# A change to a kernel

A Trainium2 kernel in raw Bass for eight cores. Each change is traced through the code before it is run; then its result is given, and at the end why.

## The inputs

From the reference program:

~~~python
D_MODEL = 1024
BATCH = 16
SEQ = 2048
DEPTH = 1
Q_BLOCK = 128
SB_HEADS = 16
SB_HEAD_DIM = 64
SB_WIDTH = SB_HEADS * SB_HEAD_DIM
CV_WIDTH = D_MODEL
CV_KERNEL = 31
LN_EPS = 1e-5
DEEPNORM_ALPHA = (2.0 * DEPTH) ** 0.25
DEEPNORM_BETA = (8.0 * DEPTH) ** -0.25
SPLIT_SIZES = (SB_WIDTH, SB_WIDTH, SB_WIDTH, SB_WIDTH, CV_WIDTH, CV_WIDTH, CV_WIDTH, D_MODEL, D_MODEL)
IN_WIDTH = sum(SPLIT_SIZES)
SPLIT_POINTS = tuple(int(i) for i in np.cumsum(SPLIT_SIZES)[:-1])
def setup_inputs(seed: int = 0) -> dict:
    key = jax.random.key(seed)
    ks = jax.random.split(key, 14)
    n = lambda kk, shape: jax.random.normal(kk, shape, dtype=jnp.float32)
    x = n(ks[0], (BATCH, SEQ, D_MODEL))
    ln_in_g = 1.0 + 0.02 * n(ks[1], (D_MODEL,))
    ln_in_b = 0.02 * n(ks[2], (D_MODEL,))
    w_in = n(ks[3], (DEPTH, D_MODEL, IN_WIDTH)) * D_MODEL ** -0.5
    w_sb_proj = n(ks[4], (DEPTH, SB_WIDTH, D_MODEL)) * (SB_WIDTH ** -0.5) * DEEPNORM_BETA
    conv_w = n(ks[5], (DEPTH, CV_KERNEL, CV_WIDTH)) * CV_KERNEL ** -0.5
    conv_b = 0.02 * n(ks[6], (DEPTH, CV_WIDTH))
    conv_ln_g = 1.0 + 0.02 * n(ks[7], (DEPTH, CV_WIDTH))
    conv_ln_b = 0.02 * n(ks[8], (DEPTH, CV_WIDTH))
    w_cv_proj = n(ks[9], (DEPTH, CV_WIDTH, D_MODEL)) * (CV_WIDTH ** -0.5) * DEEPNORM_BETA
    w_out = n(ks[10], (DEPTH, D_MODEL, D_MODEL)) * (D_MODEL ** -0.5) * DEEPNORM_BETA
    ln_post_g = 1.0 + 0.02 * n(ks[11], (DEPTH, D_MODEL))
    ln_post_b = 0.02 * n(ks[12], (DEPTH, D_MODEL))
    return {"x": x, "ln_in_g": ln_in_g, "ln_in_b": ln_in_b, "w_in": w_in,
            "w_sb_proj": w_sb_proj, "conv_w": conv_w, "conv_b": conv_b,
            "conv_ln_g": conv_ln_g, "conv_ln_b": conv_ln_b, "w_cv_proj": w_cv_proj,
            "w_out": w_out, "ln_post_g": ln_post_g, "ln_post_b": ln_post_b}
~~~

## The kernel

This version passes the check below. Parts that the changes do not touch are left out, as marked.

~~~python
import numpy as np
from contextlib import ExitStack
import concourse.bass as bass
import concourse.mybir as mybir
from concourse.bass_utils import run_bass_kernel_spmd
F32 = mybir.dt.float32
BF16 = mybir.dt.bfloat16
AF = mybir.ActivationFunctionType
ALU = mybir.AluOpType
S = 2048
D = 1024
NB = 16
NCH = 8
# ... lines 14 to 17 left out
def rev_free(ap):
    a = [list(d) for d in ap.ap]
    step, n = a[-1]
# ... lines 21 to 26 stand in the diff
LAG_T, LAG_PV = 4, 5
ITEMS = [(c, qb, hh) for c in range(NCH) for qb in range(NB) for hh in range(2)]
NI = len(ITEMS)
PROJ = [(gi, t4) for gi in range(3) for t4 in range(4)]
W_SEQ = 88
PAIRS = [(c, t4) for c in range(NCH) for t4 in range(4)]
# ... lines 33 to 46 left out
        for c, g4 in PAIRS:
            tiles.append(((s, "v", c, g4), "A" if (c + g4) % 2 == 0 else "D", c))
        for gi, t4 in PROJ:
# ... lines 50 to 54 left out
        for c, t4 in PAIRS:
            tiles.append(((s, "sg", c, t4), "A", 32 + 2 * c))
# ... lines 57 to 60 left out
                    tiles.append(((s, "uv", c + 1, t4), "D", 50 + 2 * c))
# ... lines 62 to 64 left out
                    tiles.append(((s, "cv", c, t4), "A", None))
        for c, t4 in PAIRS:
            tiles.append(((s, "zz", c, t4), "A", 64 + c))
        for c, t4 in PAIRS:
            tiles.append(((s, "pg", c, t4), "A", 72 + 2 * c))
            tiles.append(((s, "py", c, t4), "D", 73 + 2 * c))
        for tb in range(NB):
# ... lines 72 to 74 left out
ACC, OUT, EVA, EVD, W_LAST = {}, {}, {}, {}, {}
for key_, eng_, w_ in tile_plan():
    ACC[key_] = len(ACC) + 1
    OUT[key_] = eng_
    if eng_ == "A" or key_[1] == "z":
        EVA[key_] = len(EVA) + 1
    if eng_ == "D":
        EVD[key_] = len(EVD) + 1
    if w_ is not None:
        W_LAST[key_[0] * W_SEQ + w_] = ACC[key_]
EV = {"A": EVA, "D": EVD}
GRP_END, QK_END = [], []
# ... lines 87 to 94 stand in the diff
    ln_in_g = nc.dram_tensor("ln_in_g", [D], F32, kind="ExternalInput").ap()
    ln_in_b = nc.dram_tensor("ln_in_b", [D], F32, kind="ExternalInput").ap()
    w_in = nc.dram_tensor("w_in", [D, 9 * D], F32, kind="ExternalInput").ap()
# ... lines 98 to 101 left out
    cln_b = nc.dram_tensor("conv_ln_b", [D], F32, kind="ExternalInput").ap()
    w_cv = nc.dram_tensor("w_cv_proj", [D, D], F32, kind="ExternalInput").ap()
    w_out = nc.dram_tensor("w_out", [D, D], F32, kind="ExternalInput").ap()
# ... lines 105 to 110 stand in the diff
            return E(nc.sbuf_tensor(name, shape, dt))
# ... lines 112 to 122 stand in the diff
        ws = [sb("ws%d" % i, [128, NCH * 128], BF16) for i in range(NWS)]
        sg = [sb("sg%d" % i, [128, 512], F32) for i in range(2)]
        st6 = [sb("st6_%d" % i, [128, 12], F32) for i in range(10)]
# ... lines 126 to 132 stand in the diff
                return U[:, off // 2: off // 2 + nelem]
            return U[:, off // 2: off // 2 + 2 * nelem].bitcast(F32)
        lg = [E(nc.psum_tensor("lg%d" % i, [128, 1024], F32)) for i in range(2)]
        pt = [E(nc.psum_tensor("pt%d" % i, [128, 1024], BF16)) for i in range(2)]
        po = [E(nc.psum_tensor("po%d" % i, [128, 512], F32)) for i in range(2)]
        PP = [lg[0][:, 0:512], lg[0][:, 512:1024], lg[1][:, 0:512], lg[1][:, 512:1024],
              po[0][:, :], po[1][:, :]]
        hT3 = hT[:, :].rearrange("p (c t) -> p c t", c=NCH)
        vrev3 = R1[:, :].rearrange("p (b f) -> p b f", b=NB)
        m1T3 = R1[:, :].rearrange("p (c t) -> p c t", c=NCH)
# ... lines 143 to 151 stand in the diff
        xts = [uview(i * 4096, 1024, F32) for i in range(NXT)]
        t1s = [uview(20480 + i * 4096, 1024, F32) for i in range(NT1)]
        hbs = [uview(36864 + i * 2048, 1024, BF16) for i in range(NHB)]
        g_in = uview(43008, 1024, F32)
        b_in = uview(47104, 1024, F32)
        qT = [uview(i * 4096, S, BF16) for i in range(2)]
        kT = [uview(8192 + i * 4096, S, BF16) for i in range(2)]
        szT = [uview(16384 + i * 4096, S, BF16) for i in range(2)]
# ... lines 160 to 173 stand in the diff
        fxt = [uview(49152 + i * 4096, 1024, F32) for i in range(FXT)]
        ft1 = [R1[:, i * 2048:(i + 1) * 2048].bitcast(F32) for i in range(8)] + \
              [R2[:, i * 2048:(i + 1) * 2048].bitcast(F32) for i in range(8)]
# ... lines 177 to 181 left out
        s_iota = sem("s_iota")
        s_const = sem("s_const")
        s_ident = sem("s_ident")
        s_cwld = sem("s_cwld")
        s_cvld = sem("s_cvld")
        s_cwps = sem("s_cwps")
        s_x = [sem("s_x%d" % i) for i in range(NXT)]
        s_gb = sem("s_gb")
        s_bns = sem("s_bns")
        s_mv = sem("s_mv")
        s_sqrt = sem("s_sqrt")
# ... lines 193 to 198 left out
        s_ht = sem("s_ht")
        s_w = [sem("s_w%d" % i) for i in range(NWS)]
# ... lines 201 to 207 stand in the diff
        s_qk = sem("s_qk")
        s_sig = sem("s_sig")
# ... lines 210 to 212 left out
        s_wT = sem("s_wT")
        s_pv = sem("s_pv")
# ... lines 215 to 223 stand in the diff
        s_var = sem("s_var")
        s_vsq = sem("s_vsq")
        s_rs6 = sem("s_rs6")
        s_z0 = sem("s_z0")
        s_z1 = sem("s_z1")
# ... lines 229 to 235 stand in the diff
        s_fmv = sem("s_fmv")
        s_fsq = sem("s_fsq")
# ... lines 238 to 252 left out
        def barrier(e, k):
            e.drain().then_inc(s_bar, 1)
            e.wait_ge(s_bar, 5 * k)
# ... lines 256 to 275 left out
        def w_load(e, i):
            if i >= NWS:
                e.wait_ge(s_acc, W_LAST[i - NWS])
            e.dma_start(out=ws3[i % NWS], in_=w_spec(i).rearrange("(k p) n -> p k n", p=128)).then_inc(s_w[i % NWS], 16)
# ... lines 280 to 282 left out
        def sp_prog(e):
# ... lines 284 to 287 left out
            for s in range(NSEQ):
                bk = 1 + 8 * s
                e.dma_start(out=g_in, in_=ln_in_g.partition_broadcast(128)).then_inc(s_gb, 16)
                e.dma_start(out=b_in, in_=ln_in_b.partition_broadcast(128)).then_inc(s_gb, 16)
                for tb in range(NB):
                    g = s * NB + tb
                    if g >= NXT:
# ... lines 295 to 302 stand in the diff
                    if k < NB:
                        g = s * NB + k
# ... lines 305 to 308 left out
                    if 0 <= k - 14 < NB:
                        tb = k - 14
                        e.wait_ge(s_f2ab, s * NB + tb + 1)
                        e.dma_start(out=y_d[s, tb * 128:(tb + 1) * 128, :], in_=ft1[tb]).then_inc(s_y, 16)
                e.wait_ge(s_y, 16 * NB * (s + 1))
                barrier(e, bk + 8)
# ... lines 315 to 323 stand in the diff
                bk = 1 + 8 * s
                w0 = W_SEQ * s
                e.wait_ge(s_gb, 96 * s + 32)
                for tb in range(NB):
                    g = s * NB + tb
                    e.wait_ge(s_mg, g + 1)
                    if g >= NHB:
# ... lines 331 to 338 stand in the diff
                    w_load(e, w0 + i)
                barrier(e, bk + 2)
# ... lines 341 to 343 left out
                for n in range(NI):
# ... lines 345 to 354 left out
                    e.tensor_tensor(out=wb[g % NWB][:, 0:L], in0=PiX[g % NPIX][:, 0:L],
                                    in1=PiX[g % NPIX][:, 1:L + 1], op=ALU.subtract).then_inc(s_sub, 1)
                barrier(e, bk + 3)
                for i in range(16):
# ... lines 359 to 389 stand in the diff
                for j, (c, t4) in enumerate(PAIRS):
                    if t4 == 0:
# ... lines 392 to 401 stand in the diff
                e.wait_ge(s_gb, 96 * s + 96)
                for k in range(NB + 14):
                    if 0 <= k - 6 < NB:
                        tb = k - 6
                        e.wait_ge(s_fmg, s * NB + tb + 1)
                        e.tensor_tensor(out=ft1[tb], in0=ft1[tb], in1=fb_in, op=ALU.add).then_inc(s_fab, 1)
# ... lines 408 to 411 left out
                barrier(e, bk + 8)
        def pe_gemm(e, key, acc, wt, rhs3, t4):
            for kc in range(NCH):
                ins = e.matmul(out=acc, lhsT=wt[:, kc, :], rhs=rhs3[:, kc, t4 * 512:(t4 + 1) * 512],
                               start=(kc == 0), stop=(kc == NCH - 1))
            ins.then_inc(s_acc, 1)
        def bank_wait(e, key):
# ... lines 419 to 432 stand in the diff
            nqk = 0
            grp = [0, 0]
            for s in range(NSEQ):
                bk = 1 + 8 * s
                w0 = W_SEQ * s
                for tb in range(NB):
# ... lines 439 to 441 left out
                    if g >= 2:
# ... lines 443 to 449 stand in the diff
                    wt = w_wait(e, w0 + c)
                    acc = PP[j % 6]
                    if j >= 6:
                        bank_wait(e, (s, "v") + PAIRS[j - 6])
# ... lines 454 to 467 left out
                def pe_proj(c, gi, t4):
                    wt = w_wait(e, w0 + 8 + 3 * c + gi)
                    slot_wait()
# ... lines 471 to 477 stand in the diff
                    if n < NI:
# ... lines 479 to 506 left out
                    if 0 <= n - LAG_T < NI:
# ... lines 508 to 510 left out
                        for gr in range(groups_of(i)):
                            G = grp[0]
# ... lines 513 to 520 left out
                    if 0 <= n - LAG_PV < NI:
# ... lines 522 to 527 left out
                        for gr in range(groups_of(i)):
                            G = grp[1]
# ... lines 530 to 551 left out
                def bank(key):
                    if len(banks) >= 6:
                        bank_wait(e, banks[-6])
                    banks.append(key)
                    return PP[(len(banks) - 1) % 6]
                e.wait_ge(s_upad, 2 * s + 2)
                for c in range(-1, NCH):
                    if c + 1 < NCH:
                        wv_ = w_wait(e, w0 + 50 + 2 * c)
                        wg = w_wait(e, w0 + 51 + 2 * c)
                        for t4 in range(4):
# ... lines 563 to 597 stand in the diff
                        bank_wait(e, (s, "zz") + PAIRS[j - 4])
                    pe_gemm(e, (s, "zz", c, t4), PP[j % 4], wz, hT3, t4)
                barrier(e, bk + 6)
                for j, (c, t4) in enumerate(PAIRS):
                    wg = w_wait(e, w0 + 72 + 2 * c)
# ... lines 603 to 611 left out
                for tb in range(NB):
                    for half in range(2):
                        if tb >= 3:
                            bank_wait(e, (s, "f", tb - 3, half))
                        for kc in range(NCH):
                            ins = e.matmul(out=PP[(2 * tb + half) % 6], lhsT=mT3[:, kc, tb * 128:(tb + 1) * 128],
                                           rhs=wo[half][:, kc, :], start=(kc == 0), stop=(kc == NCH - 1))
                        ins.then_inc(s_acc, 1)
                barrier(e, bk + 8)
        def act_prog(e):
            barrier(e, 1)
            grp = 0
# ... lines 624 to 630 stand in the diff
                        e.wait_ge(s_mv, g + 1)
                        e.activation(out=rstd[g % NST][:, :], in_=mv[g % NST][:, 1:2], func=AF.Sqrt,
                                     bias=epsb[:, :], scale=1.0).then_inc(s_sqrt, 1)
                    if 0 <= k - 4 < NB:
# ... lines 635 to 638 left out
                        e.activation(out=t1s[g % NT1], in_=xts[g % NXT], func=AF.Identity, bias=nmr[g % NST][:, :],
# ... lines 640 to 648 stand in the diff
                    if (c + g4) % 2 == 0:
                        e.wait_ge(s_acc, ACC[s, "v", c, g4])
                        e.activation(out=vrev3[:, g4 * 4:(g4 + 1) * 4, c * 128:(c + 1) * 128],
                                     in_=PP[j % 6].rearrange("p (j f) -> p j f", j=4), func=AF.Copy).then_inc(s_evA, 1)
                barrier(e, bk + 2)
# ... lines 654 to 705 left out
                for c in range(-1, NCH):
                    if c + 1 < NCH:
                        for t4 in range(4):
                            j = 4 * (c + 1) + t4
                            e.wait_ge(s_acc, ACC[s, "ug", c + 1, t4])
                            if j >= 2:
                                e.wait_ge(s_evD, EVD[(s, "uv") + PAIRS[j - 2]])
# ... lines 713 to 743 stand in the diff
                        e.activation(out=sg[i % 2][:, :], in_=PP[i % 4], func=AF.Silu).then_inc(s_evA, 1)
                barrier(e, bk + 6)
                for j, (c, t4) in enumerate(PAIRS):
                    e.wait_ge(s_acc, ACC[s, "pg", c, t4])
# ... lines 748 to 751 left out
                for k in range(NB + 14):
# ... lines 753 to 762 left out
                    if 0 <= k - 9 < NB:
# ... lines 764 to 766 left out
                        e.activation(out=rstd[i][:, :], in_=mv[i][:, 1:2], func=AF.Sqrt,
                                     bias=epsb[:, :], scale=1.0).then_inc(s_f2sq, 1)
                    if 0 <= k - 11 < NB:
# ... lines 770 to 772 left out
                        e.activation(out=ft1[k - 11], in_=ft1[k - 11], func=AF.Identity, bias=nmr[i][:, :],
# ... lines 774 to 788 stand in the diff
                bk = 1 + 8 * s
                e.wait_ge(s_gb, 96 * s + 32)
                for k in range(NB + 5):
# ... lines 792 to 800 left out
                    if 0 <= k - 3 < NB:
# ... lines 802 to 806 left out
                        e.scalar_tensor_tensor(out=nmr[b][:, :], in0=mv[b][:, 0:1], scalar=-1.0,
                                               in1=rstd[b][:, :], op0=ALU.mult, op1=ALU.mult).then_inc(s_nmr, 1)
                    if 0 <= k - 5 < NB:
                        g = s * NB + k - 5
# ... lines 811 to 819 stand in the diff
                        e.tensor_copy(out=vrev3[:, g4 * 4:(g4 + 1) * 4, c * 128:(c + 1) * 128],
                                      in_=PP[j % 6].rearrange("p (j f) -> p j f", j=4)).then_inc(s_evD, 1)
                barrier(e, bk + 2)
# ... lines 823 to 868 left out
                bi = 0
                for c in range(-1, NCH):
                    if c + 1 < NCH:
                        for t4 in range(4):
                            j = 4 * (c + 1) + t4
# ... lines 874 to 935 stand in the diff
                    if 0 <= k - 1 < NB:
# ... lines 937 to 992 left out
    return nc
# ... lines 994 to 1000 stand in the diff
        "ln_in_b": np.ascontiguousarray(inputs["ln_in_b"], dtype=np.float32),
        "w_in": np.ascontiguousarray(inputs["w_in"][0], dtype=np.float32),
# ... lines 1003 to 1014 left out
    for i in range(n):
        m = dict(common)
        m["x"] = np.ascontiguousarray(shards[i])
# ... lines 1018 to 1021 stand in the diff
~~~

## The check

Each version is built for the chip and then run in the instruction-level simulator with its race detector on. The run must end, and the outputs must be finite and agree with the reference within bounds. A version can fail by a data race, a semaphore race, a deadlock, NaN or inf, wrong values, a read of memory that it has not written, or a refusal by the build. The simulator fills memory that was never written with NaN and refuses most reads of bytes that still belong to an earlier tile. The race detector takes semaphore waits and drains, with what follows from them, as order. Queue order serves between TensorE's matmuls and transposes, except in the row-tile case below; on another engine it does not order a compute instruction's write after an earlier compute instruction's read, whatever the distance. It also counts as data races, when nothing orders them, two engines on one PSUM bank and 32-partition quadrant, reads included; two matmuls from different row tiles of one tiling mode into one bank and quadrant; and two Pool instructions in which different Q7 cores both read or both write the same 16 partitions, the cores being counted from each operand's start partition. A wait on an engine's compute instruction covers its earlier compute instructions. Most reads of SBUF or PSUM bytes last written under another tensor's name are refused, padding included.

## Change 1, to the kernel above

~~~diff
--- before.py
+++ after.py
@@ -21,6 +21,16 @@
     off = ap.offset + step * (n - 1)
     a[-1] = [-step, n]
     return bass.AP(tensor=ap.tensor, offset=off, ap=a)
+def free_ap(ap, off, dims):
+    return bass.AP(tensor=ap.tensor, offset=ap.offset + off, ap=[list(ap.ap[0])] + [list(d) for d in dims])
+NPH = 4
+NG = 32
+ND = 9
+NJ = 36
+NTAU = S // NPH
+LAG_W = 2
+NWC = 4
+LAG_P = 12
 NXT, NT1, NHB, NST = 5, 4, 3, 5
 FXT, FT1 = 6, 16
 NPIX, NWB, NWT = 5, 5, 4
@@ -87,8 +97,6 @@
 for n_ in range(NSEQ * NI):
     GRP_END.append((GRP_END[-1] if GRP_END else 0) + groups_of(n_ % NI))
     QK_END.append((QK_END[-1] if QK_END else 0) + pieces_of(n_ % NI))
-def sq_before(m, cc):
-    return 8 * m + cc - 6 if cc >= 6 else 8 * (m - 1) + cc + (6 if cc < 2 else 0)
 def build_program():
     nc = bass.Bass("TRN2", target_bir_lowering=False)
     x_d = nc.dram_tensor("x", [NSEQ, S, D], F32, kind="ExternalInput").ap()
@@ -105,6 +113,8 @@
     ln_post_g = nc.dram_tensor("ln_post_g", [D], F32, kind="ExternalInput").ap()
     ln_post_b = nc.dram_tensor("ln_post_b", [D], F32, kind="ExternalInput").ap()
     y_d = nc.dram_tensor("y", [NSEQ, S, D], F32, kind="ExternalOutput").ap()
+    u_d = nc.dram_tensor("u_phases", [NCH, 128, NPH, NTAU], BF16, kind="Internal").ap()
+    v_d = nc.dram_tensor("v_phases", [NCH, 128, NPH, NTAU], BF16, kind="Internal").ap()
     with ExitStack() as es:
         E = es.enter_context
         def sb(name, shape, dt):
@@ -112,11 +122,12 @@
         def sem(name):
             return E(nc.semaphore(name))
         identb = sb("identb", [128, 128], BF16)
-        Jb = sb("Jb", [128, 128], BF16)
-        ones32 = sb("ones32", [128, 128], F32)
+        negmask = sb("negmask", [128, 128], BF16)
+        bones = sb("bones", [128, 128], F32)
+        mask32 = sb("mask32", [128, 32], BF16)
         epsb = sb("epsb", [128, 1], F32)
-        cw = sb("cw", [128, NCH * 31], F32)
-        cvec = sb("cvec", [128, 3 * NCH], F32)
+        wP = sb("wP", [128, NG * NJ], BF16)
+        cvec = sb("cvec", [128, 3 * NG], F32)
         hT = sb("hT", [128, NCH * S], BF16)
         R1 = sb("R1", [128, NCH * S], BF16)
         R2 = sb("R2", [128, NCH * S], BF16)
@@ -126,7 +137,7 @@
         mv = [sb("mv%d" % i, [128, 2], F32) for i in range(10)]
         rstd = [sb("rstd%d" % i, [128, 1], F32) for i in range(10)]
         nmr = [sb("nmr%d" % i, [128, 1], F32) for i in range(10)]
-        UB = 96256
+        UB = 94288
         U = sb("U", [128, UB // 2], BF16)
         def uview(off, nelem, dt):
             if dt == BF16:
@@ -143,9 +154,8 @@
         gT3 = R2[:, :].rearrange("p (c t) -> p c t", c=NCH)
         pT3 = gT3
         ws3 = [w[:, :].rearrange("p (k n) -> p k n", k=NCH) for w in ws]
-        cw3 = cw[:, :].rearrange("p (c j) -> p c j", c=NCH)
-        io1 = uview(94800, 128, F32)
-        io2 = uview(94800 + 512, 128, F32)
+        wP3 = wP[:, :].rearrange("p (g j) -> p g j", g=NG)
+        io1 = uview(64000, 128, F32)
         cwrow = uview(55296, 1024, F32)
         cvrow = uview(59392, 1024, F32)
         ident32 = uview(63488, 128, F32)
@@ -160,14 +170,19 @@
         PiX = [uview(24576 + i * 8208, S + 1, F32) for i in range(NPIX)]
         wb = [uview(65616 + i * 4096, S, BF16) for i in range(NWB)]
         wT = [uview(86096 + i * 2048, 1024, BF16) for i in range(NWT)]
-        negmask = uview(94288, 128, BF16)
         czero = po[1][:, 0:1]
-        ucT3 = uview(0, NCH * S, F32).rearrange("p (c t) -> p c t", c=NCH)
-        uT = [uview(65536 + i * 4160, S + 32, BF16) for i in range(2)]
-        Dg3 = uview(73856, 31 * 128, BF16).rearrange("p (j n) -> p j n", j=31)
-        meanA = uview(65536, S, F32)
-        rstdA = uview(65536 + 8192, S, F32)
-        tmp6 = [uview(81920 + i * 2048, 512, F32) for i in range(6)]
+        ucP = [uview(i * 2048, NTAU, F32) for i in range(NG)]
+        uW = [uview(65536 + i * 4096, S, BF16) for i in range(2)]
+        uP = [uview(73728 + i * 4160, 4 * (NTAU + 8), BF16).rearrange("p (g t) -> p g t", g=4) for i in range(2)]
+        Wc = [uview(82048 + i * 2304, ND * 128, BF16) for i in range(NWC)]
+        ysum = R2[:, 2048:3072].bitcast(F32)
+        qsum = R2[:, 3072:4096].bitcast(F32)
+        sqt = [R2[:, i * 1024:(i + 1) * 1024].bitcast(F32) for i in range(2)]
+        meanP = uview(65536, NTAU, F32)
+        rstdP = uview(65536 + 2048, NTAU, F32)
+        tn = [uview(69632 + i * 2048, NTAU, F32) for i in range(6)]
+        vP = [uview(81920 + i * 1024, NTAU, BF16) for i in range(4)]
+        vN = [uview(86016 + i * 4096, S, BF16) for i in range(2)]
         mT3 = uview(0, NCH * S, BF16).rearrange("p (c t) -> p c t", c=NCH)
         tAB = [uview(85888, 512, F32), uview(87936, 512, F32)]
         wo = [uview(32768 + i * 8192, NCH * 512, BF16).rearrange("p (k n) -> p k n", k=NCH) for i in range(2)]
@@ -201,7 +216,6 @@
         s_acc = sem("s_acc")
         s_evA = sem("s_evA")
         s_evD = sem("s_evD")
-        s_io3 = sem("s_io3")
         s_mask = sem("s_mask")
         s_pix0 = sem("s_pix0")
         s_cz = sem("s_cz")
@@ -215,9 +229,13 @@
         s_gate = sem("s_gate")
         s_upad = sem("s_upad")
         s_dg = sem("s_dg")
-        s_sqA = sem("s_sqA")
-        s_sqD = sem("s_sqD")
-        s_sqP = sem("s_sqP")
+        s_uw = sem("s_uw")
+        s_ur = [sem("s_ur%d" % i) for i in range(2)]
+        s_zero = sem("s_zero")
+        s_ys = sem("s_ys")
+        s_qs = sem("s_qs")
+        s_vw = [sem("s_vw%d" % i) for i in range(4)]
+        s_vr = [sem("s_vr%d" % i) for i in range(2)]
         s_sum = sem("s_sum")
         s_mean = sem("s_mean")
         s_m2 = sem("s_m2")
@@ -229,7 +247,6 @@
         s_z2 = sem("s_z2")
         s_z5 = sem("s_z5")
         s_madd = sem("s_madd")
-        s_mT = sem("s_mT")
         s_wo = sem("s_wo")
         s_fx = [sem("s_fx%d" % i) for i in range(FXT)]
         s_fbn = sem("s_fbn")
@@ -295,8 +312,31 @@
                         e.wait_ge(s_t1, g - NXT + 1)
                         e.wait_ge(s_mv, g - NXT + 1)
                     e.dma_start(out=xts[g % NXT], in_=x_d[s, tb * 128:(tb + 1) * 128, :]).then_inc(s_x[g % NXT], 16)
-                for j in range(7):
+                for j in range(4):
                     barrier(e, bk + 1 + j)
+                for c in range(NCH):
+                    k = s * NCH + c
+                    e.wait_ge(s_evD, EVD[s, "uv", c, 3])
+                    e.dma_start(out=u_d[c], in_=uW[c % 2].rearrange("p (a t) -> p a t", a=NPH)).then_inc(s_uw, 16)
+                    e.wait_ge(s_uw, 16 * (k + 1))
+                    if c >= 2:
+                        e.wait_ge(s_acc, ACC[s, "cv", c - 2, 3])
+                    for g4 in range(4):
+                        e.dma_start(out=uP[c % 2][:, g4, 0:NTAU],
+                                    in_=u_d[c, g4 * 32:(g4 + 1) * 32].rearrange("c a t -> a c t")).then_inc(s_ur[c % 2], 16)
+                barrier(e, bk + 5)
+                for g in range(NG):
+                    c, g4 = g // 4, g % 4
+                    e.wait_ge(s_z2, s * NG + g + 1)
+                    e.dma_start(out=v_d[c, g4 * 32:(g4 + 1) * 32].rearrange("c a t -> a c t"), in_=vP[g % 4]).then_inc(s_vw[g % 4], 16)
+                    if g4 == 3:
+                        for j in range(4):
+                            e.wait_ge(s_vw[j], 16 * (s * NCH + c + 1))
+                        if c >= 2:
+                            e.wait_ge(s_z5, s * 32 + 4 * (c - 1))
+                        e.dma_start(out=vN[c % 2].rearrange("p (a t) -> p a t", a=NPH), in_=v_d[c]).then_inc(s_vr[c % 2], 16)
+                barrier(e, bk + 6)
+                barrier(e, bk + 7)
                 for v, t in ((ln_in_g, fg_in), (ln_in_b, fb_in), (ln_post_g, fg_po), (ln_post_b, fb_po)):
                     e.dma_start(out=t, in_=v.partition_broadcast(128)).then_inc(s_gb, 16)
                 for k in range(NB + 14):
@@ -315,9 +355,11 @@
         def pool_prog(e):
             e.iota(io1, pattern=[[1, 128]], base=0, channel_multiplier=-1,
                    allow_small_or_imprecise_dtypes=True).then_inc(s_iota, 1)
-            e.iota(io2, pattern=[[1, 128]], base=-127, channel_multiplier=1,
-                   allow_small_or_imprecise_dtypes=True).then_inc(s_iota, 1)
-            e.memset(ones32[:, :], 1.0).then_inc(s_const, 1)
+            e.memset(wP[:, :], 0.0).then_inc(s_const, 1)
+            e.memset(bones[:, :], 0.0).then_inc(s_const, 1)
+            e.wait_ge(s_const, 2)
+            for a in range(NPH):
+                e.memset(bones[32 * a:32 * (a + 1), 32 * a:32 * (a + 1)], 1.0 / D).then_inc(s_const, 1)
             e.memset(epsb[:, :], EPS).then_inc(s_const, 1)
             barrier(e, 1)
             for s in range(NSEQ):
@@ -331,8 +373,6 @@
                         e.wait_ge(s_ltr, g - NHB + 1)
                     e.tensor_tensor(out=hbs[g % NHB], in0=t1s[g % NT1], in1=b_in, op=ALU.add).then_inc(s_hb, 1)
                 barrier(e, bk + 1)
-                e.iota(io1, pattern=[[1, 128]], base=0, channel_multiplier=-1,
-                       allow_small_or_imprecise_dtypes=True).then_inc(s_io3, 1)
                 for i in range(NPIX):
                     e.memset(PiX[i][:, 0:1], 1.0).then_inc(s_pix0, 1)
                 for i in range(NCH):
@@ -359,31 +399,35 @@
                     w_load(e, w0 + 32 + i)
                 barrier(e, bk + 4)
                 for i in range(2):
-                    e.memset(uT[i][:, S:S + 32], 0.0).then_inc(s_upad, 1)
-                for i in range(16):
+                    e.memset(uP[i][:, :, NTAU:NTAU + 8], 0.0).then_inc(s_upad, 1)
+                e.memset(ysum, 0.0).then_inc(s_zero, 1)
+                e.memset(qsum, 0.0).then_inc(s_zero, 1)
+                e.wait_ge(s_zero, 2 * s + 2)
+                for i in range(6):
                     w_load(e, w0 + 48 + i)
+                for g in range(NG):
+                    if g % 4 == 0:
+                        for i in range(6 + g // 2, min(16, 8 + g // 2)):
+                            w_load(e, w0 + 48 + i)
+                    k = s * NG + g
+                    e.wait_ge(s_evA, EVA[s, "cv", g // 4, g % 4])
+                    if k:
+                        e.wait_ge(s_ys, k)
+                    e.tensor_tensor(out=ysum, in0=ysum, in1=ucP[g], op=ALU.add).then_inc(s_ys, 1)
+                    if k:
+                        e.wait_ge(s_qs, k)
+                    e.tensor_tensor(out=qsum, in0=qsum, in1=sqt[g % 2], op=ALU.add).then_inc(s_qs, 1)
                 barrier(e, bk + 5)
-                for t4 in range(4):
-                    tsl = slice(t4 * 512, (t4 + 1) * 512)
-                    for cc in range(NCH):
-                        if cc % 3 == 1:
-                            if t4 > 0 or cc >= 6:
-                                e.wait_ge(s_sum, 2 * sq_before(4 * s + t4, cc) + 2)
-                            e.tensor_tensor(out=tmp6[cc % 6], in0=ucT3[:, cc, tsl], in1=ucT3[:, cc, tsl],
-                                            op=ALU.mult).then_inc(s_sqP, 1)
-                    e.wait_ge(s_mean, s * 4 + t4 + 1)
-                    e.tensor_tensor(out=rstdA[:, tsl], in0=meanA[:, tsl], in1=meanA[:, tsl],
-                                    op=ALU.mult).then_inc(s_m2, 1)
                 for i in range(4):
                     w_load(e, w0 + 64 + i)
-                for i in range(32):
-                    t4 = i % 4
-                    if i % 4 == 0 and i // 4 + 4 < 8:
-                        w_load(e, w0 + 64 + i // 4 + 4)
-                    e.wait_ge(s_z0, s * 32 + i + 1)
-                    e.wait_ge(s_rs6, 4 * (s + 1))
-                    e.tensor_tensor(out=tmp6[i % 6], in0=tmp6[i % 6], in1=rstdA[:, t4 * 512:(t4 + 1) * 512],
-                                    op=ALU.mult).then_inc(s_z1, 1)
+                e.wait_ge(s_mean, s + 1)
+                e.tensor_tensor(out=rstdP, in0=meanP, in1=meanP, op=ALU.mult).then_inc(s_m2, 1)
+                for g in range(NG):
+                    if g % 4 == 0 and g // 4 + 4 < 8:
+                        w_load(e, w0 + 64 + g // 4 + 4)
+                    e.wait_ge(s_z0, s * NG + g + 1)
+                    e.wait_ge(s_rs6, s + 1)
+                    e.tensor_tensor(out=tn[g % 6], in0=tn[g % 6], in1=rstdP, op=ALU.mult).then_inc(s_z1, 1)
                 barrier(e, bk + 6)
                 for i in range(4):
                     w_load(e, w0 + 72 + i)
@@ -392,10 +436,9 @@
                         for i in range(2 * c + 4, min(16, 2 * c + 6)):
                             w_load(e, w0 + 72 + i)
                     k = s * 32 + j
-                    a = tAB[j % 2]
                     e.wait_ge(s_evD, EVD[s, "py", c, t4])
-                    e.tensor_tensor(out=a, in0=a, in1=m1T3[:, c, t4 * 512:(t4 + 1) * 512],
-                                    op=ALU.add).then_inc(s_madd, 1)
+                    e.tensor_tensor(out=mT3[:, c, t4 * 512:(t4 + 1) * 512], in0=tAB[j % 2],
+                                    in1=m1T3[:, c, t4 * 512:(t4 + 1) * 512], op=ALU.add).then_inc(s_madd, 1)
                 barrier(e, bk + 7)
                 for i in range(2):
                     e.dma_start(out=wo[i], in_=w_out[:, i * 512:(i + 1) * 512].rearrange("(k p) n -> p k n", p=128)).then_inc(s_wo, 16)
@@ -419,14 +462,16 @@
             e.wait_ge(rel[OUT[key]], EV[OUT[key]][key])
         def pe_prog(e):
             e.wait_ge(s_cwld, 16)
-            e.wait_ge(s_ident, 3)
-            for cc in range(NCH):
-                ins = e.matmul(out=po[0][:, cc * 32: cc * 32 + 31], lhsT=cwrow[0:31, cc * 128:(cc + 1) * 128],
-                               rhs=ident32[0:31, 0:31], start=True, stop=True)
+            e.wait_ge(s_ident, 2)
+            for g in range(NG):
+                ins = e.matmul(out=lg[0][:, g * 32: g * 32 + 31],
+                               lhsT=free_ap(cwrow[0:31, :], g * 32, [[0, NPH], [1, 32]]),
+                               rhs=rev_free(ident32[0:31, 0:31]), start=True, stop=True)
             ins.then_inc(s_cwps, 1)
             e.wait_ge(s_cvld, 48)
-            for cc in range(NCH):
-                ins = e.matmul(out=po[1][:, cc * 4: cc * 4 + 3], lhsT=cvrow[0:3, cc * 128:(cc + 1) * 128],
+            for g in range(NG):
+                ins = e.matmul(out=po[1][:, g * 4: g * 4 + 3],
+                               lhsT=free_ap(cvrow[0:3, :], g * 32, [[0, NPH], [1, 32]]),
                                rhs=ident32[0:3, 0:3], start=True, stop=True)
             ins.then_inc(s_cwps, 1)
             barrier(e, 1)
@@ -443,7 +488,7 @@
                         e.wait_ge(s_ht, g - 1)
                     for fc in range(NCH):
                         ins = e.matmul(out=lg[b][:, fc * 128:(fc + 1) * 128], lhsT=hbs[g % NHB][:, fc * 128:(fc + 1) * 128],
-                                       rhs=Jb[:, :], start=True, stop=True)
+                                       rhs=identb[:, :], start=True, stop=True)
                     ins.then_inc(s_ltr, 1)
                 barrier(e, bk + 1)
                 for j, (c, g4) in enumerate(PAIRS):
@@ -471,7 +516,7 @@
                     key = (s, "qkz"[gi], c, t4)
                     pe_gemm(e, key, lg[len(slots) % 2][:, 0:512], wt, hT3, t4)
                     slots.append(("proj", key))
-                e.wait_ge(s_mask, s + 1)
+                e.wait_ge(s_mask, 1)
                 for gi, t4 in PROJ:
                     pe_proj(0, gi, t4)
                 for n in range(NI + LAG_PV):
@@ -563,35 +608,20 @@
                             pe_gemm(e, (s, "uv", c + 1, t4), bank((s, "uv", c + 1, t4)), wv_, hT3, t4)
                             pe_gemm(e, (s, "ug", c + 1, t4), bank((s, "ug", c + 1, t4)), wg, hT3, t4)
                     if c >= 0:
-                        e.wait_ge(s_dg, s * NCH + c + 1)
-                        for t4 in range(4):
-                            e.wait_ge(s_evD, EVD[s, "uv", c, min(3, t4 + 1)])
-                            acc = bank((s, "cv", c, t4))
-                            for j in range(31):
-                                o = t4 * 512 + 30 - j
-                                ins = e.matmul(out=acc, lhsT=Dg3[:, j, :], rhs=uT[c % 2][:, o:o + 512],
-                                               start=(j == 0), stop=(j == 30))
+                        e.wait_ge(s_ur[c % 2], 64 * (s * NCH // 2 + c // 2 + 1))
+                        for g4 in range(4):
+                            g = 4 * c + g4
+                            e.wait_ge(s_dg, s * NG + g + 1)
+                            acc = bank((s, "cv", c, g4))
+                            for d in range(ND):
+                                ins = e.matmul(out=acc, lhsT=Wc[g % NWC][:, d * 128:(d + 1) * 128],
+                                               rhs=uP[c % 2][:, g4, d:d + NTAU], start=(d == 0), stop=(d == ND - 1))
                             ins.then_inc(s_acc, 1)
                 barrier(e, bk + 5)
-                for t4 in range(4):
-                    tsl = slice(t4 * 512, (t4 + 1) * 512)
-                    s1, s2 = PP[(2 * t4) % 6], PP[(2 * t4 + 1) % 6]
-                    if t4 == 3:
-                        e.wait_ge(s_mean, s * 4 + 1)
-                        e.wait_ge(s_var, s * 4 + 1)
-                    for cc in range(NCH):
-                        e.matmul(out=s1, lhsT=ones32[:, :], rhs=ucT3[:, cc, tsl],
-                                 start=(cc == 0), stop=(cc == NCH - 1)).then_inc(s_sum, 1)
-                        m = 4 * s + t4
-                        if cc % 3 == 0:
-                            e.wait_ge(s_sqA, m * 3 + cc // 3 + 1)
-                        elif cc % 3 == 1:
-                            e.wait_ge(s_sqP, m * 3 + cc // 3 + 1)
-                        else:
-                            e.wait_ge(s_sqD, m * 2 + cc // 3 + 1)
-                        e.matmul(out=s2, lhsT=ones32[:, :], rhs=tmp6[cc % 6],
-                                 start=(cc == 0), stop=(cc == NCH - 1)).then_inc(s_sum, 1)
-                e.wait_ge(s_var, s * 4 + 4)
+                e.wait_ge(s_ys, NG * (s + 1))
+                e.matmul(out=PP[4], lhsT=bones[:, :], rhs=ysum, start=True, stop=True).then_inc(s_sum, 1)
+                e.wait_ge(s_qs, NG * (s + 1))
+                e.matmul(out=PP[5], lhsT=bones[:, :], rhs=qsum, start=True, stop=True).then_inc(s_sum, 1)
                 for j, (c, t4) in enumerate(PAIRS):
                     wz = w_wait(e, w0 + 64 + c)
                     if j >= 4:
@@ -624,7 +654,7 @@
             nqk = 0
             for s in range(NSEQ):
                 bk = 1 + 8 * s
-                e.wait_ge(s_const, 2)
+                e.wait_ge(s_const, 7)
                 for k in range(NB + 8):
                     if 0 <= k - 2 < NB:
                         g = s * NB + k - 2
@@ -640,9 +670,9 @@
                                      scale=rstd[g % NST][:, :]).then_inc(s_t1, 1)
                     if 0 <= k - 8 < NB:
                         g = s * NB + k - 8
-                        tr = NB - 1 - (k - 8)
+                        tb = k - 8
                         e.wait_ge(s_ltr, g + 1)
-                        e.activation(out=hT3[:, :, tr * 128:(tr + 1) * 128],
+                        e.activation(out=hT3[:, :, tb * 128:(tb + 1) * 128],
                                      in_=lg[(k - 8) % 2][:, :].rearrange("p (c t) -> p c t", c=NCH), func=AF.Copy).then_inc(s_ht, 1)
                 barrier(e, bk + 1)
                 for j, (c, g4) in enumerate(PAIRS):
@@ -713,31 +743,29 @@
                             e.activation(out=sg[j % 2][:, :], in_=PP[(bi + 1) % 6], func=AF.Sigmoid).then_inc(s_evA, 1)
                             bi += 2
                     if c >= 0:
-                        for t4 in range(4):
-                            e.wait_ge(s_acc, ACC[s, "cv", c, t4])
-                            e.activation(out=ucT3[:, c, t4 * 512:(t4 + 1) * 512], in_=PP[bi % 6], func=AF.Identity,
-                                         bias=cvec[:, c:c + 1], scale=1.0).then_inc(s_evA, 1)
+                        for g4 in range(4):
+                            g = 4 * c + g4
+                            e.wait_ge(s_acc, ACC[s, "cv", c, g4])
+                            e.activation(out=ucP[g], in_=PP[bi % 6], func=AF.Identity,
+                                         bias=cvec[:, g:g + 1], scale=1.0)
+                            if g >= 2:
+                                e.wait_ge(s_qs, s * NG + g - 1)
+                            e.activation(out=sqt[g % 2], in_=PP[bi % 6], func=AF.Square,
+                                         bias=cvec[:, g:g + 1], scale=1.0).then_inc(s_evA, 1)
                             bi += 1
                 barrier(e, bk + 5)
-                for t4 in range(4):
-                    tsl = slice(t4 * 512, (t4 + 1) * 512)
-                    for cc in range(0, NCH, 3):
-                        m = 4 * s + t4
-                        if t4 > 0 or cc >= 6:
-                            e.wait_ge(s_sum, 2 * sq_before(m, cc) + 2)
-                        e.activation(out=tmp6[cc % 6], in_=ucT3[:, cc, tsl], func=AF.Square).then_inc(s_sqA, 1)
-                    e.wait_ge(s_var, s * 4 + t4 + 1)
-                    e.activation(out=rstdA[:, tsl], in_=rstdA[:, tsl], func=AF.Sqrt, bias=epsb[:, :], scale=1.0).then_inc(s_vsq, 1)
-                for k in range(32 + 5):
-                    if 0 <= k - 2 < 32:
-                        i = k - 2
-                        c = i // 4
-                        e.wait_ge(s_z1, s * 32 + i + 1)
-                        e.activation(out=tmp6[i % 6], in_=tmp6[i % 6], func=AF.Silu,
-                                     bias=cvec[:, 2 * NCH + c:2 * NCH + c + 1],
-                                     scale=cvec[:, NCH + c:NCH + c + 1]).then_inc(s_z2, 1)
-                    if 0 <= k - 4 < 32:
-                        i = k - 4
+                e.wait_ge(s_var, s + 1)
+                e.activation(out=rstdP, in_=rstdP, func=AF.Sqrt, bias=epsb[:, :], scale=1.0).then_inc(s_vsq, 1)
+                for k in range(NG + LAG_P):
+                    if 0 <= k - LAG_W < NG:
+                        g = k - LAG_W
+                        e.wait_ge(s_z1, s * NG + g + 1)
+                        if g >= 4:
+                            e.wait_ge(s_vw[g % 4], 16 * (s * NCH + g // 4))
+                        e.activation(out=vP[g % 4], in_=tn[g % 6], func=AF.Silu, bias=cvec[:, 2 * NG + g:2 * NG + g + 1],
+                                     scale=cvec[:, NG + g:NG + g + 1]).then_inc(s_z2, 1)
+                    if 0 <= k - LAG_P + 1 < 32:
+                        i = k - LAG_P + 1
                         e.wait_ge(s_acc, ACC[(s, "zz") + PAIRS[i]])
                         if i >= 2:
                             e.wait_ge(s_z5, s * 32 + i - 1)
@@ -774,15 +802,25 @@
                                      scale=rstd[i][:, :]).then_inc(s_f2t, 1)
                 barrier(e, bk + 8)
         def dve_prog(e):
-            e.wait_ge(s_iota, 2)
+            e.wait_ge(s_iota, 1)
             e.tensor_single_scalar(out=identb[:, :], in_=io1, scalar=0.0, op=ALU.is_equal).then_inc(s_ident, 1)
-            e.tensor_single_scalar(out=Jb[:, :], in_=io2, scalar=0.0, op=ALU.is_equal).then_inc(s_ident, 1)
             e.tensor_single_scalar(out=ident32, in_=io1, scalar=0.0, op=ALU.is_equal).then_inc(s_ident, 1)
+            e.tensor_scalar(out=negmask[:, :], in0=io1, scalar1=0.0, scalar2=-30000.0,
+                            op0=ALU.is_le, op1=ALU.mult).then_inc(s_mask, 1)
+            e.wait_ge(s_ident, 2)
+            for a in range(NPH):
+                ins = e.tensor_copy(out=mask32[32 * a:32 * (a + 1), :],
+                                    in_=ident32[32 * a:32 * (a + 1), 32 * a:32 * (a + 1)])
+            ins.then_inc(s_ident, 1)
+            e.wait_ge(s_const, 2)
             e.wait_ge(s_cwps, 1)
-            e.tensor_copy(out=cw3, in_=po[0][:, 0:256].rearrange("p (c j) -> p c j", c=NCH)[:, :, 0:31])
+            lg3 = lg[0][:, :].rearrange("p (g j) -> p g j", g=NG)
+            for a in range(NPH):
+                e.tensor_copy(out=wP3[32 * a:32 * (a + 1), :, NPH - 1 - a:NPH - 1 - a + 31],
+                              in_=lg3[32 * a:32 * (a + 1), :, 0:31])
             e.wait_ge(s_cwps, 2)
-            e.tensor_copy(out=cvec[:, :].rearrange("p (i c) -> p i c", i=3),
-                          in_=po[1][:, 0:32].rearrange("p (c i) -> p c i", c=NCH)[:, :, 0:3].rearrange("p c i -> p i c"))
+            e.tensor_copy(out=cvec[:, :].rearrange("p (i g) -> p i g", i=3),
+                          in_=po[1][:, 0:128].rearrange("p (g i) -> p g i", g=NG)[:, :, 0:3].rearrange("p g i -> p i g"))
             barrier(e, 1)
             grp = 0
             for s in range(NSEQ):
@@ -811,9 +849,6 @@
                         e.wait_ge(s_t1, g + 1)
                         e.tensor_tensor(out=t1s[g % NT1], in0=t1s[g % NT1], in1=g_in, op=ALU.mult).then_inc(s_mg, 1)
                 barrier(e, bk + 1)
-                e.wait_ge(s_io3, s + 1)
-                e.tensor_scalar(out=negmask, in0=io1, scalar1=0.0, scalar2=-30000.0,
-                                op0=ALU.is_le, op1=ALU.mult).then_inc(s_mask, 1)
                 for j, (c, g4) in enumerate(PAIRS):
                     if (c + g4) % 2 == 1:
                         e.wait_ge(s_acc, ACC[s, "v", c, g4])
@@ -874,62 +909,52 @@
                             e.wait_ge(s_acc, ACC[s, "uv", c + 1, t4])
                             e.wait_ge(s_evA, EVA[s, "ug", c + 1, t4])
                             if c >= 1:
-                                e.wait_ge(s_acc, ACC[s, "cv", c - 1, t4])
-                            e.tensor_tensor(out=uT[(c + 1) % 2][:, t4 * 512:(t4 + 1) * 512], in0=PP[bi % 6],
-                                            in1=sg[j % 2][:, :], op=ALU.mult).then_inc(s_evD, 1)
+                                e.wait_ge(s_uw, 16 * (s * NCH + c))
+                            e.tensor_tensor(out=free_ap(uW[(c + 1) % 2], t4 * 128, [[1, 128], [NTAU, NPH]]),
+                                            in0=PP[bi % 6].rearrange("p (t a) -> p t a", a=NPH),
+                                            in1=sg[j % 2][:, :].rearrange("p (t a) -> p t a", a=NPH),
+                                            op=ALU.mult).then_inc(s_evD, 1)
                             bi += 2
                     if c >= 0:
                         bi += 4
-                        if c >= 1:
-                            e.wait_ge(s_acc, ACC[s, "cv", c - 1, 3])
-                        ida = identb[:, :]
-                        cwa = cw3[:, c, :]
-                        e.tensor_tensor(out=Dg3,
-                                        in0=bass.AP(tensor=ida.tensor, offset=ida.offset, ap=[list(ida.ap[0]), [0, 31], list(ida.ap[1])]),
-                                        in1=bass.AP(tensor=cwa.tensor, offset=cwa.offset, ap=[list(cwa.ap[0]), list(cwa.ap[1]), [0, 128]]),
-                                        op=ALU.mult).then_inc(s_dg, 1)
+                    for g in range(4 * c + 4, 4 * c + 8):
+                        if 0 <= g < NG:
+                            if g >= NWC:
+                                e.wait_ge(s_acc, ACC[s, "cv", (g - NWC) // 4, (g - NWC) % 4])
+                            e.tensor_tensor(out=Wc[g % NWC].rearrange("p (d b n) -> p d b n", d=ND, b=NPH),
+                                            in0=free_ap(mask32[:, :], 0, [[0, ND], [0, NPH], [1, 32]]),
+                                            in1=free_ap(wP[:, :], g * NJ + NPH - 1, [[NPH, ND], [-1, NPH], [0, 32]]),
+                                            op=ALU.mult).then_inc(s_dg, 1)
                 barrier(e, bk + 5)
-                for t4 in range(4):
-                    tsl = slice(t4 * 512, (t4 + 1) * 512)
-                    m = 4 * s + t4
-                    for cc in (2, 5):
-                        if t4 > 0:
-                            e.wait_ge(s_sum, 2 * sq_before(m, cc) + 2)
-                        e.tensor_tensor(out=tmp6[cc % 6], in0=ucT3[:, cc, tsl], in1=ucT3[:, cc, tsl], op=ALU.mult).then_inc(s_sqD, 1)
-                    e.wait_ge(s_sum, 16 * m + 15)
-                    e.tensor_single_scalar(out=meanA[:, tsl], in_=PP[(2 * t4) % 6], scalar=1.0 / D, op=ALU.mult).then_inc(s_mean, 1)
-                    e.wait_ge(s_sum, 16 * m + 16)
-                    e.wait_ge(s_m2, m + 1)
-                    e.scalar_tensor_tensor(out=rstdA[:, tsl], in0=PP[(2 * t4 + 1) % 6], scalar=1.0 / D, in1=rstdA[:, tsl],
-                                           op0=ALU.mult, op1=ALU.subtract).then_inc(s_var, 1)
-                    e.wait_ge(s_vsq, m + 1)
-                    e.reciprocal(out=rstdA[:, tsl], in_=rstdA[:, tsl]).then_inc(s_rs6, 1)
-                for k in range(32 + 5):
-                    if k < 32:
-                        c, t4 = PAIRS[k]
+                e.wait_ge(s_sum, 2 * s + 1)
+                e.tensor_copy(out=meanP, in_=PP[4]).then_inc(s_mean, 1)
+                e.wait_ge(s_sum, 2 * s + 2)
+                e.wait_ge(s_m2, s + 1)
+                e.tensor_tensor(out=rstdP, in0=PP[5], in1=rstdP, op=ALU.subtract).then_inc(s_var, 1)
+                e.wait_ge(s_vsq, s + 1)
+                e.reciprocal(out=rstdP, in_=rstdP).then_inc(s_rs6, 1)
+                for k in range(NG + LAG_P):
+                    if k < NG:
                         if k >= 6:
-                            e.wait_ge(s_z5, s * 32 + k - 5)
-                        e.wait_ge(s_sum, 64 * (s + 1))
-                        e.wait_ge(s_mean, 4 * (s + 1))
-                        e.tensor_tensor(out=tmp6[k % 6], in0=ucT3[:, c, t4 * 512:(t4 + 1) * 512],
-                                        in1=meanA[:, t4 * 512:(t4 + 1) * 512], op=ALU.subtract).then_inc(s_z0, 1)
-                    if 0 <= k - 5 < 32:
-                        i = k - 5
+                            e.wait_ge(s_z2, s * NG + k - 5)
+                        e.wait_ge(s_mean, s + 1)
+                        e.tensor_tensor(out=tn[k % 6], in0=ucP[k], in1=meanP, op=ALU.subtract).then_inc(s_z0, 1)
+                    if 0 <= k - LAG_P < 32:
+                        i = k - LAG_P
                         c, t4 = PAIRS[i]
-                        e.wait_ge(s_z2, s * 32 + i + 1)
+                        e.wait_ge(s_vr[c % 2], 16 * (s * NCH // 2 + c // 2 + 1))
                         e.wait_ge(s_evA, EVA[s, "zz", c, t4])
-                        e.tensor_tensor(out=pT3[:, c, t4 * 512:(t4 + 1) * 512], in0=tmp6[i % 6], in1=sg[i % 2][:, :],
+                        e.tensor_tensor(out=pT3[:, c, t4 * 512:(t4 + 1) * 512].rearrange("p (t a) -> p t a", a=NPH),
+                                        in0=free_ap(vN[c % 2], t4 * 128, [[1, 128], [NTAU, NPH]]),
+                                        in1=sg[i % 2][:, :].rearrange("p (t a) -> p t a", a=NPH),
                                         op=ALU.mult).then_inc(s_z5, 1)
                 barrier(e, bk + 6)
                 for j, (c, t4) in enumerate(PAIRS):
                     e.wait_ge(s_acc, ACC[s, "py", c, t4])
                     e.wait_ge(s_evA, EVA[s, "pg", c, t4])
                     if j >= 2:
-                        e.wait_ge(s_mT, s * 32 + j - 1)
+                        e.wait_ge(s_madd, s * 32 + j - 1)
                     e.tensor_tensor(out=tAB[j % 2], in0=PP[(2 * j + 1) % 6], in1=sg[j % 2][:, :], op=ALU.mult).then_inc(s_evD, 1)
-                    lo = S - (t4 + 1) * 512
-                    e.wait_ge(s_madd, s * 32 + j + 1)
-                    e.tensor_copy(out=rev_free(mT3[:, c, lo:lo + 512]), in_=tAB[j % 2]).then_inc(s_mT, 1)
                 barrier(e, bk + 7)
                 e.wait_ge(s_gb, 96 * s + 96)
                 for k in range(NB + 14):
@@ -994,7 +1019,7 @@
 _CACHE = {}
 def kernel(**inputs):
     n = 8
-    x = np.ascontiguousarray(inputs["x"], dtype=np.float32)
+    x = np.ascontiguousarray(np.asarray(inputs["x"], dtype=np.float32)[:, ::-1, :])
     shards = x.reshape(n, NSEQ, S, D)
     common = {
         "ln_in_g": np.ascontiguousarray(inputs["ln_in_g"], dtype=np.float32),
@@ -1018,4 +1043,4 @@
         in_maps.append(m)
     res = run_bass_kernel_spmd(nc, in_maps, core_ids=list(range(n)))
     out = np.concatenate([np.asarray(r["y"]) for r in res.results], axis=0)
-    return out.reshape(16, S, D).astype(np.float32)
+    return np.ascontiguousarray(out.reshape(16, S, D)[:, ::-1, :]).astype(np.float32)
~~~

### Trace

1. Hunks, in order.
   - Helpers and constants: `free_ap`, `NPH = 4`, `NG = 32`, `LAG_W = 2`, `LAG_P = 12`; `sq_before` goes.
   - DRAM `u_d`, `v_d`. SBUF: `negmask`, `bones`, `mask32`, `wP`, a larger `cvec`; `UB` becomes 94288.
   - U views: `ucP`, `uW`, `uP`, `Wc`, `meanP`, `rstdP`, `tn`, `vP`, `vN`; R2 views `ysum`, `qsum`, `sqt`.
   - Semaphores `s_uw`, `s_ur`, `s_zero`, `s_ys`, `s_qs`, `s_vw`, `s_vr` come in.
   - SP: phase shuffles through DRAM. Pool: new memsets, sums, weight loads.
   - PE: group setup matmuls, 9-tap convolution, two sum matmuls, `s_var` wait removed. ACT: Square beside each cv copy, zz lag now 11.
   - DVE: setup copies, `Wc`, normalisation, z5 lag 12, reversal removed. Host: x and y flipped in time.

2. Space. Do the views fit U?
   - `ucP` ends at 65536, `uW` at 73728, `uP` at 73728+8320=82048, `Wc` at 82048+9216=91264.
   - `tn` ends at 69632+12288=81920, `vP` at 86016, `vN` at 94208, `wT` at 86096+8192=94288=UB. All fit.
   - `io1` occupies 64000..64512, after `ident32` (63488..64000). Nothing overlaps within a phase.

3. SBUF total, because `NWS` is in a line left out.
   - Old bytes per partition without `ws`: 256+256+512+4+992+96 for constants, 98304 for hT, R1 and R2, 4096 for `sg`, 480+80+40+40 for statistics, 96256 for U. The sum is 201412.
   - The Trainium skill's SBUF page gives about 208 KiB usable. That leaves about 11,400, and each `ws` slot takes 2048: five are 10240, six are 12288. So `NWS` is at most 5 by that limit.
   - New, without `ws`: 256+256+512+64+4+2304+384+98304+4096+640+94288 = 201108. With five slots it is 211348, which fits before padding.

4. Setup. `s_const` receives 1+1+4+1=7, and ACT's `wait_ge(s_const, 7)` needs all of it. DVE's `wait_ge(s_const, 2)` covers the wP memset, since Pool itself waits for 2 before adding more. `s_ident` reaches 2 before the mask32 copies.
   - The PE filter output has g=31 at columns 992..1022 of `lg[0]`, and no output crosses column 512.
   - Reversal puts tap 30-j at j, and 1024 fp32 columns span two banks, which DVE reads after `s_cwps`.
   - Question: do bones[32:64] and the full `epsb` memset clash between Q7 cores? They write different bytes in the same partitions with no wait between them. Read by partition alone, the checker's Pool rule could object; the bytes do not overlap. This stays a doubt.

5. Convolution shuffle. DVE writes uW[(c+1)%2] after `wait_ge(s_uw, 16 * (s * NCH + c))`, which is chunk c-1's store. For c=1 that is 16, chunk 0. SP waits for the store before it loads `uP`, and from c=2 also for cv c-2.
   - PE waits for 64*(4s+c//2+1): chunk 0 needs 64, chunk 2 needs 128, four DMAs each. The next increments on that semaphore follow cv of the same parity, hence follow PE's wait.
   - d=8 reads columns 8..519 of 520; the pad comes from the `s_upad` memsets. Every byte has a writer.

6. Sums. Square for g=2 waits `s_qs` for 1 in s=0, so Pool has read sqt[0]. Pool waits for EVA of cv g, which covers the Identity before the Square. `s_ys` and `s_qs` order each in-place add. PE reads `ysum` after 32 increments, and pT3 chunk 1 overwrites it only after `s_sum`. PP[4] and PP[5] are po banks while zz uses the four lg banks, so the removed `s_var` wait is not missed there.

7. Normalisation queue. Pool runs, per g:
   - `if g % 4 == 0 and g // 4 + 4 < 8:` → `w_load(e, w0 + 64 + g // 4 + 4)`, then the z1 multiply.
   - `w_load` waits on `s_acc` for `W_LAST[i - NWS]`, and index 64+c is the zz chunk c, last tile t4=3.
   - PE zz j waits for the release of zz j-4, by ACT.
   - ACT at trip k first waits `s_z1` for g=k-2, then evacuates zz i = k-11.

8. Can Pool's load wait for a zz that ACT cannot yet release? First the old code, to bound `NWS`. Old ACT evacuated i=k-4 after z1 of k-2.
   - With NWS=4, Pool at i=4 loads 69 and waits for W_LAST[65], zz j=7. That needs the release of zz 3 at k=7, hence z1 of 5, which Pool has not issued: a cycle. The old version passes, so `NWS` is not 4; fewer slots only wait on later tiles.
   - With NWS=5, i=8 loads 70 and waits for zz j=7, needing z1 up to 5: done. i=12 waits for j=11, needing zz 7 at k=11, z1 up to 9: done. So 5 suits the old code and step 3.

9. The new code with NWS=5.
   - g=0 loads 68, waits for W_LAST[63] (done). g=4 loads 69, waits for W_LAST[64], zz j=3, whose bank needs no release.
   - g=8 loads 70 and waits for W_LAST[65], zz j=7. PE did j=0..3 and stops at j=4 on the release of zz 0.
   - ACT releases zz 0 at k=11, after waiting at k=10 for z1 of g=8. Pool issues z1 of g=8 only after that `w_load`. The wait sits on Pool's own queue, so nothing overtakes it.
   - Cycle: Pool waits for PE's j=7, PE for ACT's release of zz 0, ACT for Pool's z1 of 8. DVE stalls at k=14 on `s_z2` for g=8.
   - Six slots would only shift it: g=12 waits for j=7, whose release of zz 3 is at k=14, after z1 of 12.

10. Remaining places. `s_vw` counts (16*(8s+g//4)) and SP's z5 wait 4*(c-1) match their reuse. The final add into mT3 has `s_madd` before `tAB` reuse. The host flip replaces both reversals consistently.

11. Weighing: the cycle of step 9 occurs on every schedule, in the first sequence, with the slot count that the space and the old version's success leave. The Pool core doubt of step 4 is weaker. The forecast is a deadlock in the normalisation phase.

Verdict before the run: it deadlocks (chance of passing: 7 in 100).

### Result

The version was refused by the build.

~~~text
AssertionError: matmul: the stationary operand (lhsT) lowers to [[23572, 31], [0, 4], [1, 32]], which must be a [K, M] pattern with exactly one free dimension (got 3 dims including the partition dim); slice or rearrange lhsT so its free dims merge (the compiler back end: "RHS AP can only have one free dimension")
  line 1038, in kernel: nc = build_program()
  line 1013, in build_program: block.tensor(pe_prog)
  line 467, in pe_prog: ins = e.matmul(out=lg[0][:, g * 32: g * 32 + 31],
~~~

## Trying a fix

The build stops at `lhsT=free_ap(cwrow[0:31, :], g * 32, [[0, NPH], [1, 32]])`: 31 rows of pitch 23572, then free dims [0, 4] and [1, 32]. A step of 0 beside 1 cannot merge, and a stationary operand takes one free dimension. `cvrow` repeats the slip. The fourfold copy must exist in memory, so DVE writes it into idle U; PE reads 128 dense columns. Mended too: step 9's cycle, by later zz loads; step 4's doubt, since `bones[32:64]` puts core 0 where `epsb` puts core 2, so `epsb` moves before the wait. As precautions, `negmask` stays an access pattern for left-out lines, and shuffle DMAs pairing [128, 512] with [4, 32, 512] become equal-shaped ones, four per `vP` store with `s_vw` counts of 64.

~~~diff
--- before.py
+++ after.py
@@ -123,5 +123,5 @@
             return E(nc.semaphore(name))
         identb = sb("identb", [128, 128], BF16)
-        negmask = sb("negmask", [128, 128], BF16)
+        negmask = sb("negmask", [128, 128], BF16)[:, :]
         bones = sb("bones", [128, 128], F32)
         mask32 = sb("mask32", [128, 32], BF16)
@@ -159,4 +159,6 @@
         cwrow = uview(55296, 1024, F32)
         cvrow = uview(59392, 1024, F32)
+        cwrep = uview(0, NG * 128, F32)
+        cvrep = uview(16384, NG * 128, F32)
         ident32 = uview(63488, 128, F32)
         xts = [uview(i * 4096, 1024, F32) for i in range(NXT)]
@@ -322,15 +324,17 @@
                     if c >= 2:
                         e.wait_ge(s_acc, ACC[s, "cv", c - 2, 3])
-                    for g4 in range(4):
-                        e.dma_start(out=uP[c % 2][:, g4, 0:NTAU],
-                                    in_=u_d[c, g4 * 32:(g4 + 1) * 32].rearrange("c a t -> a c t")).then_inc(s_ur[c % 2], 16)
+                    for a in range(NPH):
+                        e.dma_start(out=uP[c % 2][32 * a:32 * (a + 1), :, 0:NTAU],
+                                    in_=u_d[c, :, a, :].rearrange("(g n) t -> n g t", g=4)).then_inc(s_ur[c % 2], 16)
                 barrier(e, bk + 5)
                 for g in range(NG):
                     c, g4 = g // 4, g % 4
                     e.wait_ge(s_z2, s * NG + g + 1)
-                    e.dma_start(out=v_d[c, g4 * 32:(g4 + 1) * 32].rearrange("c a t -> a c t"), in_=vP[g % 4]).then_inc(s_vw[g % 4], 16)
+                    for a in range(NPH):
+                        e.dma_start(out=v_d[c, g4 * 32:(g4 + 1) * 32, a, :],
+                                    in_=vP[g % 4][32 * a:32 * (a + 1), :]).then_inc(s_vw[g % 4], 16)
                     if g4 == 3:
                         for j in range(4):
-                            e.wait_ge(s_vw[j], 16 * (s * NCH + c + 1))
+                            e.wait_ge(s_vw[j], 64 * (s * NCH + c + 1))
                         if c >= 2:
                             e.wait_ge(s_z5, s * 32 + 4 * (c - 1))
@@ -358,8 +362,8 @@
             e.memset(wP[:, :], 0.0).then_inc(s_const, 1)
             e.memset(bones[:, :], 0.0).then_inc(s_const, 1)
-            e.wait_ge(s_const, 2)
+            e.memset(epsb[:, :], EPS).then_inc(s_const, 1)
+            e.wait_ge(s_const, 3)
             for a in range(NPH):
                 e.memset(bones[32 * a:32 * (a + 1), 32 * a:32 * (a + 1)], 1.0 / D).then_inc(s_const, 1)
-            e.memset(epsb[:, :], EPS).then_inc(s_const, 1)
             barrier(e, 1)
             for s in range(NSEQ):
@@ -424,6 +428,6 @@
                 e.tensor_tensor(out=rstdP, in0=meanP, in1=meanP, op=ALU.mult).then_inc(s_m2, 1)
                 for g in range(NG):
-                    if g % 4 == 0 and g // 4 + 4 < 8:
-                        w_load(e, w0 + 64 + g // 4 + 4)
+                    if g % 4 == 0 and 3 <= g // 4 < 7:
+                        w_load(e, w0 + 64 + g // 4 + 1)
                     e.wait_ge(s_z0, s * NG + g + 1)
                     e.wait_ge(s_rs6, s + 1)
@@ -462,15 +466,13 @@
             e.wait_ge(rel[OUT[key]], EV[OUT[key]][key])
         def pe_prog(e):
-            e.wait_ge(s_cwld, 16)
-            e.wait_ge(s_ident, 2)
+            e.wait_ge(s_ident, 5)
             for g in range(NG):
                 ins = e.matmul(out=lg[0][:, g * 32: g * 32 + 31],
-                               lhsT=free_ap(cwrow[0:31, :], g * 32, [[0, NPH], [1, 32]]),
+                               lhsT=cwrep[0:31, g * 128:(g + 1) * 128],
                                rhs=rev_free(ident32[0:31, 0:31]), start=True, stop=True)
             ins.then_inc(s_cwps, 1)
-            e.wait_ge(s_cvld, 48)
             for g in range(NG):
                 ins = e.matmul(out=po[1][:, g * 4: g * 4 + 3],
-                               lhsT=free_ap(cvrow[0:3, :], g * 32, [[0, NPH], [1, 32]]),
+                               lhsT=cvrep[0:3, g * 128:(g + 1) * 128],
                                rhs=ident32[0:3, 0:3], start=True, stop=True)
             ins.then_inc(s_cwps, 1)
@@ -762,5 +764,5 @@
                         e.wait_ge(s_z1, s * NG + g + 1)
                         if g >= 4:
-                            e.wait_ge(s_vw[g % 4], 16 * (s * NCH + g // 4))
+                            e.wait_ge(s_vw[g % 4], 64 * (s * NCH + g // 4))
                         e.activation(out=vP[g % 4], in_=tn[g % 6], func=AF.Silu, bias=cvec[:, 2 * NG + g:2 * NG + g + 1],
                                      scale=cvec[:, NG + g:NG + g + 1]).then_inc(s_z2, 1)
@@ -813,5 +815,11 @@
                                     in_=ident32[32 * a:32 * (a + 1), 32 * a:32 * (a + 1)])
             ins.then_inc(s_ident, 1)
-            e.wait_ge(s_const, 2)
+            e.wait_ge(s_cwld, 16)
+            e.tensor_copy(out=cwrep[0:31, :].rearrange("p (g a n) -> p g a n", g=NG, a=NPH),
+                          in_=free_ap(cwrow[0:31, :], 0, [[32, NG], [0, NPH], [1, 32]])).then_inc(s_ident, 1)
+            e.wait_ge(s_cvld, 48)
+            e.tensor_copy(out=cvrep[0:3, :].rearrange("p (g a n) -> p g a n", g=NG, a=NPH),
+                          in_=free_ap(cvrow[0:3, :], 0, [[32, NG], [0, NPH], [1, 32]])).then_inc(s_ident, 1)
+            e.wait_ge(s_const, 3)
             e.wait_ge(s_cwps, 1)
             lg3 = lg[0][:, :].rearrange("p (g j) -> p g j", g=NG)
~~~

Both setup operands become [K, 128] with one free dimension; the copies fill U bytes 0..32768, idle before barrier 1, and `s_ident` reaches 5. Loads 68 to 71 now come at g=12, 16, 20, 24. With five slots, load 70 at g=20 needs z1 only up to 12, and load 71 at g=24 only up to 16, so the cycle is gone. Risks are the negative step of the moving identity, left-out lines, and a fault that only the run can show. Chance of passing: 62 in 100.

The patched version passed the check.

The pass confirms that dense operands let the build finish, and the patched version passes the whole check; it was not run on a chip. The patch cures the fault. The sentence that the fourfold copy must exist in memory was too strong: four matmuls per group, each with a plain 32-column slice as `lhsT` and its own 32 output partitions, would also give a single free dimension. That form was not tried. The later zz loads, the moved `epsb` memset, the `negmask` view and the reshaped shuffle DMAs were not tested alone; the `negmask` hunk guesses at left-out lines. Given up: zz weights are asked for one chunk ahead, not four.

## Why change 1 failed

The rule comes from the build's message: the stationary operand takes one free dimension. Two free dims of more than one element merge only if the outer step equals the inner count times the inner step, 32 here, and the repeat steps by 0. Before the change, `lhsT=cwrow[0:31, cc * 128:(cc + 1) * 128]` was a single run, and so was the slice of `cvrow`.

On a chip. The build refuses this version, so no program exists and nothing reaches a chip.

The trace in hindsight. Step 4 went wrong. It checked the outputs of the filter matmuls (columns 992 to 1022) and the reversed taps, but never the stationary operand. The dims list, beside the plain slice it replaced, showed the second free dim.

Step 4 also left the `bones` memsets as a doubt, though the printed check decides it. Counted from start partition 32, core 0 writes partitions 32 to 47; in the `epsb` memset core 2 writes them, with no wait between. By that rule this is a data race even on different bytes. It was not run alone.

The cycle of step 9 recounts correctly for five slots, but that count is inferred and the cycle was not run. Its remark that DVE stalls at k=14 on `s_z2` is wrong: DVE would stop at k=12, where its z5 for i=0 waits on `s_evA` for zz 0, which ACT cannot release. The build refusal comes first in any case.

The patched version has neither: `epsb` is filled before the wait that precedes the partial `bones` memsets, and loads 68 to 71 come at g = 12, 16, 20 and 24.

To carry over. When a change replaces a sliced matmul `lhsT` with a hand-built access pattern, write out its dims and check that the free ones merge into one; a zero-step repeat over a longer run does not.
